# A change to a kernel

A Trainium2 kernel in Tile for eight cores. Each change is traced through the code before it is run; then its result is given, and at the end why.

## The inputs

From the reference program:

~~~python
D_MODEL = 2048
BATCH = 1
SEQ = 256
DEPTH = 4
GRID_W = 64
CTX_LEN = 256
N_MIXERS = 3
D_BRANCH = D_MODEL
NORM_EPS = 1e-6
FOURIER_GROUPS = 8
HEAD_DIM = 64
N_HEADS = D_BRANCH // HEAD_DIM
N_KV_HEADS = 4
GQA_GROUP = N_HEADS // N_KV_HEADS
WINDOW = 128
BLOCK = 128
BAND = 3 * BLOCK
ROPE_BASE = 10000.0
ATTN_SCALE = HEAD_DIM ** -0.5
NEG_INF = -1e30
ATTN_IN = (N_HEADS + 2 * N_KV_HEADS) * HEAD_DIM + D_BRANCH
CONV_WIDTH = 31
N_FOURIER_LAYERS = (DEPTH + 2) // 3
N_ATTN_LAYERS = (DEPTH + 1) // 3
N_CONV_LAYERS = DEPTH // 3
kernel_name = 'hybrid_fourier_window_conformer_dit'
_drawn_inputs = setup_float32
def setup_float32(seed: int = 0) -> dict:
    key = jax.random.key(0)
    ks = jax.random.split(key, 20)
    f32 = jnp.float32
    def nrm(k, shape, s):
        return jax.random.normal(k, shape, f32) * s
    d, e = D_MODEL, D_BRANCH
    return {
        'x': nrm(ks[0], (BATCH, SEQ, d), 1.0),
        'c': nrm(ks[1], (BATCH, d), 1.0),
        'ctx': nrm(ks[2], (BATCH, CTX_LEN, d), 1.0),
        'c_ctx': nrm(ks[3], (d,), 1.0),
        'norm_g': 1.0 + nrm(ks[4], (DEPTH, d), 0.05),
        'ada_w': nrm(ks[5], (DEPTH, d, 3 * d), 0.5 * d ** -0.5),
        'ada_b': nrm(ks[6], (DEPTH, 3 * d), 0.02),
        'four_w_in': nrm(ks[7], (N_FOURIER_LAYERS, d, 2 * e), d ** -0.5),
        'four_w_out': nrm(ks[8], (N_FOURIER_LAYERS, e, d), e ** -0.5),
        'attn_w_in': nrm(ks[9], (N_ATTN_LAYERS, d, ATTN_IN), d ** -0.5),
        'attn_sink': nrm(ks[10], (N_ATTN_LAYERS, N_HEADS), 0.5),
        'attn_w_out': nrm(ks[11], (N_ATTN_LAYERS, e, d), e ** -0.5),
        'conv_w_in': nrm(ks[12], (N_CONV_LAYERS, d, 3 * e), d ** -0.5),
        'conv_dw_w': nrm(ks[13], (N_CONV_LAYERS, CONV_WIDTH, e), CONV_WIDTH ** -0.5),
        'conv_dw_b': nrm(ks[14], (N_CONV_LAYERS, e), 0.02),
        'conv_ln_g': 1.0 + nrm(ks[15], (N_CONV_LAYERS, e), 0.05),
        'conv_ln_b': nrm(ks[16], (N_CONV_LAYERS, e), 0.02),
        'conv_w_out': nrm(ks[17], (N_CONV_LAYERS, e, d), e ** -0.5),
        'final_g': 1.0 + nrm(ks[18], (d,), 0.05),
    }
def setup_float32(seed=0):
    import zlib
    import numpy as np
    out = dict(_drawn_inputs(seed))
    spreads = {}
    factors = {'ctx': 4.026,
     'norm_g': 3.09,
     'ada_b': 2.86,
     'attn_sink': 64.0,
     'conv_dw_b': 8.0,
     'conv_ln_g': 7.604,
     'conv_ln_b': 25.312}
    for name, (base, spread) in spreads.items():
        noise = np.random.default_rng([zlib.crc32(name.encode()), seed]).standard_normal(out[name].shape)
        drawn = base * np.exp(spread * noise) if base else spread * noise
        out[name] = __import__('jax').numpy.asarray(drawn.astype(out[name].dtype))
    for name, factor in factors.items():
        out[name] = (out[name] * factor).astype(out[name].dtype)
    return out
def setup_inputs():
    return {k: jnp.asarray(v).astype(jnp.bfloat16) for k, v in setup_float32(0).items()}
~~~

## The kernel

This version passes the check below. Parts that the changes do not touch are left out, as marked.

~~~python
import numpy as np
import ml_dtypes
import concourse.bass as bass
from concourse import mybir
BF = mybir.dt.bfloat16
F32 = mybir.dt.float32
FR = mybir.dt.float32r
AF = mybir.ActivationFunctionType
ALU = mybir.AluOpType
AX = mybir.AxisListType
G = [list(range(8))]
D = 2048
T = 256
EPS = 1e-6
def input_shard_spec():
    return {}
def _consts():
    eye = np.eye(128)
    n = np.arange(256)
    ang = 2.0 * np.pi * ((n[:, None] * n[None, :]) % 256) / 256.0
    c, s = np.cos(ang) / 16.0, np.sin(ang) / 16.0
    cs = np.concatenate([c, s], axis=1)
    cs = cs[:128]
    t = np.arange(256)
    row, col = (t // 64).astype(np.float64), (t % 64).astype(np.float64)
# ... lines 26 to 28 left out
    cos, sin = np.tile(np.cos(a), (2, 1)), np.tile(np.sin(a), (2, 1))
# ... lines 30 to 63 left out
def kernel(tc, ins, outs):
# ... lines 65 to 74 left out
    ET = mybir.EngineType
# ... lines 76 to 84 left out
    ):
        def psa(shape=(128, 512), dt=F32):
            return ppa.tile(list(shape), dt, name="psa", tag="psa")
        def psb(shape=(128, 512), dt=F32):
            return ppb.tile(list(shape), dt, name="psb", tag="psb")
        def pso(shape=(128, 512), dt=F32):
            return ppo.tile(list(shape), dt, name="pso", tag="pso")
        def gt(name, shape, dt=BF):
            return gat.tile(shape, dt, name=name)
        XGx, XGc = gt("xgx", [128, 16 * 258]), gt("xgc", [128, 16 * 258])
        YGx, YGc = gt("ygx", [128, 16 * T]), gt("ygc", [128, 16 * T])
        def full(t, n):
            return t[:, 0 : 16 * n].rearrange("p (k f) -> p k f", k=16)
        def halves(t, n):
            return [
                t[:, 0 : 16 * n].rearrange("p (k f) -> p k f", k=16),
                t[:, 16 * n : 16 * (n + 128)].rearrange("p (k f) -> p k f", k=16),
            ]
# ... lines 103 to 107 left out
        OG = [YGc[:, h * 2048 : (h + 1) * 2048].rearrange("p (r f) -> p r f", r=8) for h in range(2)]
        shared = [XGx, XGc, YGx, YGc]
        def stat(name, n):
            t = gt(name, [128, 8, n], F32)
            shared.append(t)
            return t[:]
        SS0 = stat("ss0", 4)
        SCG = stat("scg", 2)
# ... lines 116 to 119 left out
        SSF = [stat(f"ssf{h}", 1) for h in range(2)]
        SHG = gt("shg", [128, 16, 4])
# ... lines 122 to 125 left out
        ):
            free_sems = list(cc.sems)
            def send(dst, src, pat):
                s = free_sems.pop(0)
                inc = cc.remote_dma_broadcast_einops(dst, src[:], remote_sem=s, repeat=pat)
                cc.wait_inc(s, inc, acquire=[dst])
            PK = "R p k f -> S p (R k) f"
            PM = "R p f -> S p R f"
            cb = per.tile([128, 384], BF, name="cb")
            cf = per.tile([128, 258], FR, name="cf")
            cst = per.tile([128, 1024], FR, name="cst")
            ropet = per.tile([128, 896], FR, name="ropet")
            rotb = per.tile([128, 384], BF, name="rotb")
            eye = cb[:, 0:128]
            vec = per.tile([32, 128], BF, name="vec")
            veca = per.tile([32, 128], BF, name="veca")
            vecb = per.tile([6, 128], BF, name="vecb")
            vec2 = per.tile([62, 128], BF, name="vec2")
            sinkb = per.tile([128, 4], F32, name="sinkb")
            nsink = per.tile([128, 4], F32, name="nsink")
            sink_bf = per.tile([128, 4], BF, name="sink_bf")
            gb_bf = per.tile([128, T], BF, name="gb_bf")
            fg_bf = per.tile([128, T], BF, name="fg_bf")
            xtok = [per.tile([128, 2, T], BF, name="xtokx"), per.tile([128, 2, T], BF, name="xtokc")]
            def off(base=0, w=256):
                return bass.ds(pid * w + base, w)
            def cols(ap, **kw):
                return ap.rearrange("a (k c) -> a k c", c=128)
            warm = per.tile([128, 1], F32, name="warm")
# ... lines 155 to 164 left out
            SYNC = mybir.DependencyInfo(mybir.DependencyClass.Sync, mybir.DependencyReason.DATA)
            pieces_of = {}
            lags = [4]
            def hold(unit, piece, inst):
                tc.add_manual_dep(pieces_of[unit][piece], inst.ins.name, SYNC, reason="the exchange goes ahead of this weight piece")
            def paced(unit, dst, src):
                lag = lags[0]
                i = sp.dma_start(out=dst, in_=src).ins
                pieces_of.setdefault(unit, []).append(i)
                if len(chain) >= lag:
                    tc.add_manual_dep(i, chain[-lag], SYNC, reason="few weight pieces in the DMA rings at a time")
                chain.append(i.name)
            def load(name, w, base, pieces=4):
                t = wp.tile([128, 16, 256], BF, name=name, tag="w")
                src = w.rearrange("(k p) c -> p k c", p=128)
                n = 16 // pieces
                for i in range(pieces):
                    paced(name, t[:, i * n : (i + 1) * n, :], src[:, i * n : (i + 1) * n, off(base)])
                units[name] = t
            def load_ada(l, w):
                load(f"{w}{l}", ins["ada_w"][l], {"sh": 0, "sc": 1, "gt": 2}[w] * D)
# ... lines 186 to 204 left out
            wkv = per.tile([128, 16, 128], BF, name="wkv")
# ... lines 206 to 229 left out
            load("wz3", ins["four_w_in"][1], D)
            load_ada(3, "gt")
            sp.dma_start(out=gb_bf[:], in_=ins["ada_b"][3][off(2 * D)].partition_broadcast(128))
            sp.dma_start(out=fg_bf[:], in_=ins["final_g"][off()].partition_broadcast(128))
            load("wo3", ins["four_w_out"][1], 0)
            CS = cst[:].rearrange("p (k c) -> p k c", k=2)
            COS, SIN = ropet[:, 0:256].bitcast(F32), ropet[:, 256:512].bitcast(F32)
            ROT, IDUP, RDUP = ropet[:, 512:640], ropet[:, 640:768], ropet[:, 768:896]
            MASK = [cb[:, 128:256], cb[:, 256:384]]
            SEL, SELB, EYER = cf[:, 0:2], cf[:, 2:130], cf[:, 130:258]
            EYEF = EYER.bitcast(F32)
            ones_bf = per.tile([128, 1], BF, name="ones_bf")
            ones_r = per.tile([128, 128], FR, name="ones_r")
            csil = per.tile([128, 16, 32], BF, name="csil")
            shp = per.tile([128, 16, 32], BF, name="shp")
            gpad = per.tile([128, 2, T + 30], BF, name="gpad")
            v.memset(ones_bf[:], 1.0)
            v.tensor_copy(ones_r[:], ones_bf[:, 0:1].to_broadcast([128, 128]))
            mhalf = per.tile([128, 4], F32, name="mhalf")
            v.memset(mhalf[:], -0.5)
            v.memset(csil[:], 0.0)
            v.memset(shp[:], 0.0)
            v.memset(gpad[:], 0.0)
            vc = per.tile([128, 40], F32, name="vc")
            pt = psb((128, 32), BF)
            pe.transpose(pt[:], vec[:], eye[0:32, 0:32])
            cs32 = per.tile([128, 32], F32, name="cs32")
            act.activation(cs32[:], pt[:], AF.Silu)
            for i in range(2):
                hi, src = csil[:, :, i], cs32[:, 16 * i : 16 * i + 16]
                v.tensor_copy(hi, src)
                v.tensor_tensor(out=csil[:, :, 2 + i], in0=src, in1=hi, op=ALU.subtract)
            pt = psb((128, 32), BF)
            pe.transpose(pt[:], veca[:], eye[0:32, 0:32])
            v.tensor_copy(vc[:, 0:32], pt[:])
            NG = vc[:, 0:8].rearrange("p (l k) -> p l k", l=4)
            AB = vc[:, 8:32].rearrange("p (l j k) -> p l j k", l=4, j=3)
            DWB, LNG, LNB = vc[:, 32:34], vc[:, 34:36], vc[:, 36:38]
            scb1 = per.tile([128, 4, 2], F32, name="scb1")
            v.tensor_scalar(out=scb1[:], in0=AB[:, :, 1, :], scalar1=1.0, scalar2=None, op0=ALU.add)
            xT = [per.tile([128, 2, T], F32, name="xTx"), per.tile([128, 2, T], F32, name="xTc")]
            def stream_in(s, pt):
                for k in range(2):
                    for b in range(2):
                        pe.transpose(pt[:, k, b * 128 : (b + 1) * 128], xtok[s][:, b, k * 128 : (k + 1) * 128], eye)
            ada = {}
            fin = {}
            def row_product(stat_cols, w, ev):
                pr = psb((128, 256))
                for k in range(16):
                    j = k % 4
                    pe.matmul(pr[32 * j : 32 * j + 32, :], stat_cols[:, k, :], w[:, k, :], start=(k < 4), stop=(k >= 12),
                              tile_position=(0, 32 * j))
                rows = sb.tile([128, 256], FR, name="rows", bufs=4)
                if ev == "v":
                    v.tensor_copy(rows[:], pr[:])
                else:
                    act.copy(rows[:], pr[:])
                return rows
            def row_cols(rows):
                pc = psb((128, 2, 2))
                for h in range(2):
                    pe.matmul(pc[:, h, :], rows[:, h * 128 : (h + 1) * 128], SEL, start=True, stop=True)
                return pc
            def ada_rows(l, w, ev="v"):
                return row_product(csil, units[f"{w}{l}"], ev)
            def ada_fin(l, w, rows, streams=None):
                if isinstance(rows, tuple):
                    pc, t = rows
                else:
                    pc = row_cols(rows)
                    t = per.tile([128, 2, 2], F32, name=f"ada_{w}{l}")
                j = {"sh": 0, "sc": 1, "gt": 2}[w]
                bias = scb1[:, l, :] if w == "sc" else AB[:, l, j, :]
                if streams is None:
                    streams = (0,) if l > 1 or (l == 1 and w == "gt") else (0, 1)
                for s in streams:
                    fin["last"] = v.tensor_tensor(out=t[:, s, :], in0=pc[:, :, s], in1=bias, op=ALU.add)
                    if w == "sc":
                        fin["last"] = v.tensor_tensor(out=t[:, s, :], in0=t[:, s, :], in1=NG[:, l, :], op=ALU.mult)
                ada[(w, l)] = t
                return pc, t
            HALF = [slice(0, 128), slice(128, 256)]
            ALL = slice(0, T)
            def stat_cols(dst, sq, h):
                p = psb((128, 2))
                for k in range(2):
                    pe.matmul(p[:], sq[:, k, h * 128 : (h + 1) * 128], ones_r[:, 0:2], start=(k == 0), stop=(k == 1))
                return v.tensor_copy(dst, p[:, 0:1])
            def rsqrt_d(tot, n):
                y = sb.tile([128, n], F32, name="rsq", bufs=6)
                e = sb.tile([128, n], F32, name="rse", bufs=6)
                v.tensor_scalar(out=e[:], in0=tot, scalar1=D * EPS, scalar2=None, op0=ALU.add)
                gp.tensor_tensor(out=y[:], in0=e[:], in1=mhalf[:, 0:n], op=ALU.pow)
                return y
            SQD = D ** 0.5
            def rms_cols(ss, n):
                tot = sb.tile([128, n], F32, name="tot", bufs=4)
                v.tensor_reduce(out=tot[:], in_=ss.rearrange("p r h -> p h r"), axis=AX.X, op=ALU.add)
                return rsqrt_d(tot[:], n)
            def bcast(colvals, scale):
                n = len(colvals)
                dgt = sb.tile([128, 512], FR, name="dgt", bufs=2)
                p = pso((128, n * 128))
                for i, cv in enumerate(colvals):
                    v.tensor_scalar(out=dgt[:, i * 128 : (i + 1) * 128], in0=EYEF, scalar1=cv, scalar2=scale[i], op0=ALU.mult, op1=ALU.mult)
                pe.matmul(p[:], ones_r[:], dgt[:, 0 : n * 128], start=True, stop=True)
                return p
            def rstd_bc(ss, n, dst, w=None):
                w = rms_cols(ss, n) if w is None else w
                p = bcast([w[:, i : i + 1] for i in range(n)], [SQD] * n)
                act.copy(dst, p[:])
            def proj(wt, b, xg, n, mid=None):
                p = psa((128, n))
                for k in range(16):
                    if mid and k in mid:
                        mid[k]()
                    pe.matmul(p[:], wt[:, k, b * 128 : (b + 1) * 128], xg[:, k, 0:n], start=(k == 0), stop=(k == 15))
                return p
            def bias_of(p, col, half=False):
                bt = sb.tile([128, 1], F32, name="bt", bufs=16)
                v.reduce_sum(out=bt[:], in_=p[:, col : col + 2], axis=AX.X)
                return bt
            def scaled(p, rstd):
                n = rstd.shape[-1]
                t = sb.tile([128, n], F32, name="scl", tag=f"scl{n}", bufs=7 if n == 256 else 4)
                v.tensor_tensor(out=t[:], in0=p[:, 0:n], in1=rstd, op=ALU.mult)
                return t
            def dft1(u, tb, uc, us):
                p = psa()
                for dk in range(2):
                    pe.matmul(p[:], u[:, dk, tb * 128 : (tb + 1) * 128], CS[:, dk, :], start=(dk == 0), stop=(dk == 1))
                v.tensor_copy(uc[:, tb, :], p[:, 0:256])
                act.mul(us[:, tb, :], p[:, 256:512], -1.0)
            def dft2(uc, us, b, tok):
                n = tok.stop - tok.start
                p = psa((128, n))
                for tk in range(2):
                    pe.matmul(p[:], uc[:, tk, b * 128 : (b + 1) * 128], CS[:, tk, tok.start : tok.stop], start=(tk == 0), stop=False)
                    pe.matmul(p[:], us[:, tk, b * 128 : (b + 1) * 128], CS[:, tk, 256 + tok.start : 256 + tok.stop], start=False, stop=(tk == 1))
                return p
            def four_y(uc, us, sz, tok, y):
                for b in range(2):
                    p = dft2(uc, us, b, tok)
                    i = v.tensor_tensor(out=y[:, b, :], in0=p[:], in1=sz[:, b, tok], op=ALU.mult)
                return i
            def msg(n):
                t = sb.tile([128, 2 * 258], BF, name="msg", tag="msg", bufs=6)
                return t[:, 0 : 2 * n].rearrange("p (k f) -> p k f", k=2)
            def smsg(n, dt=F32):
                return sb.tile([128, n], dt, name="smsg", tag=f"smsg{n}", bufs=4)
            def act_tile(name, tag):
                return sb.tile([128, 2, T], F32 if tag == "sz" else FR, name=name, tag=tag)
            def shift_cols(l, s, xm, n):
                sh = ada[("sh", l)][:, s, :]
                v.tensor_copy(xm[:, :, n], sh)
                v.tensor_tensor(out=xm[:, :, n + 1], in0=sh, in1=xm[:, :, n], op=ALU.subtract)
            def pre_x(l, s):
                a, g = ada[("sc", l + 1)], ada[("gt", l)]
                xa = sb.tile([128, 2, T], F32, name="xa", tag="xa")
                ga = sb.tile([128, 2], F32, name="ga")
                for k in range(2):
                    act.activation(xa[:, k, :], xT[s][:, k, :], AF.Identity, scale=a[:, s, k : k + 1])
                v.tensor_tensor(out=ga[:], in0=a[:, s, :], in1=g[:, s, :], op=ALU.mult)
                return xa, ga
            def squares(s, tok):
                n = tok.stop - tok.start
                if n == T:
                    sq = sb.tile([128, 2, T], F32, name="sq", tag="xa")[:].bitcast(FR)
                else:
                    sq = sb.tile([128, 2, n], FR, name="sq")[:]
                act.activation(sq, xT[s][:, :, tok], AF.Square)
                return sq
            dg = per.tile([128, 31, 2, 128], BF, name="dg")
            def taps(a, b, eng):
                for i in range(a, b):
                    if eng is v:
                        v.tensor_scalar(out=dg[:, i // 2, i % 2, :], in0=eye, scalar1=dwc[:, i : i + 1], scalar2=None, op0=ALU.mult)
                    else:
                        act.mul(dg[:, i // 2, i % 2, :], eye, dwc[:, i : i + 1])
            def heat(n):
                p = psa()
                for _ in range(n):
                    pe.matmul(p[:, 0:384], eye, cb[:], start=True, stop=True)
# ... lines 414 to 419 left out
            def x_in(b, ks):
                for k in ks:
                    pe.transpose(slots[k][:, b * 128 : (b + 1) * 128], xall[:, b, k * 128 : (k + 1) * 128], eye)
# ... lines 423 to 434 left out
            sgf = SCG.rearrange("p r k -> p (r k)")
            def scale_in(ks, eng):
                for k in ks:
                    if eng is v:
                        v.tensor_scalar(out=XG0[0][:, k, :], in0=slots[k], scalar1=sgf[:, k : k + 1], scalar2=None, op0=ALU.mult)
                    else:
                        act.mul(XG0[0][:, k, :], slots[k], sgf[:, k : k + 1])
            xm = msg(T)
            ssm = smsg(4)
            for s in (1, 0):
                for h in range(2):
                    junk = sb.tile([128, T], BF, name="raw")
# ... lines 447 to 452 left out
                i = v.tensor_scalar(out=xm[:, k, :], in0=pts[1][:, k, :], scalar1=ada[("sc", 0)][:, 1, k : k + 1], scalar2=None, op0=ALU.mult)
# ... lines 454 to 460 left out
            dwc = per.tile([128, 62], F32, name="dwc")
# ... lines 462 to 473 left out
            rs0 = sb.tile([128, 2, T], F32, name="rs0", tag="rs", bufs=1)
# ... lines 475 to 487 left out
            def z0(s, b):
                return scaled(proj(units["wz0"], b, XG0[s], T), rs0[:, s, :])
            zt = [z0(0, 0)]
            rows = ada_rows(0, "sh")
            shm = sb.tile([128, 2, 4], BF, name="shm")
            def shifts():
                ada_fin(0, "sh", rows)
                sh = ada[("sh", 0)]
                v.tensor_copy(shm[:, :, 0:2], sh[:].rearrange("p s k -> p k s"))
                v.tensor_tensor(out=shm[:, :, 2:4], in0=sh[:].rearrange("p s k -> p k s"), in1=shm[:, :, 0:2], op=ALU.subtract)
                send(SHG[:], shm, PK)
# ... lines 499 to 503 left out
            b0 = per.tile([128, 2, 2, 2], F32, name="b0")
# ... lines 505 to 507 left out
            def biases():
                v.tensor_copy(b0[:, 0, :, :], row_cols(rows)[:])
                v.tensor_copy(b0[:, 1, :, :], row_cols(rz)[:])
# ... lines 511 to 541 left out
            def out_block(l, s, wo, yg, tok, pre, xm, b):
                xa, ga = pre
                n = tok.stop - tok.start
                p = proj(wo, b, yg, n)
                return lambda: (
                    v.scalar_tensor_tensor(out=xm[:, b, 0:n], in0=p[:], scalar=ga[:, b : b + 1], in1=xa[:, b, tok], op0=ALU.mult, op1=ALU.add),
                    v.scalar_tensor_tensor(out=xT[s][:, b, tok], in0=p[:], scalar=ada[("gt", l)][:, s, b : b + 1],
                                           in1=xT[s][:, b, tok], op0=ALU.mult, op1=ALU.add),
                )[0]
# ... lines 551 to 565 left out
            sqc = squares(1, ALL)
            act.activation(warm[:], warm[:], AF.Exp)
            taps(54, 62, act)
            rs1 = sb.tile([128, 2, T], F32, name="rs1", tag="rs", bufs=1)
            kvb = act_tile("kvb", "u")[:].rearrange("p a b -> p (a b)")
            def kv(s, p):
                bt = bias_of(p, T)
                t = scaled(p, rs1[:, s, :])
                act.activation(kvb[:, s * 256 : (s + 1) * 256], t[:], AF.Identity, bias=bt[:])
            p = proj(wkv, 0, XG1[0], 258)
            ssm = smsg(2)
# ... lines 577 to 582 left out
            qb = act_tile("qb", "uc")
            qr = act_tile("qr", "us")
            K = act_tile("K", "u")[:].rearrange("p a b -> p (a b)")
            V = per.tile([128, 4, 64], BF, name="V")
            def qproj(b, p):
                bt = bias_of(p, T)
                t = scaled(p, rs1[:, 0, :])
                act.activation(qb[:, b, :], t[:], AF.Identity, bias=bt[:])
                t1 = sb.tile([128, T], F32, name="t1")
                gp.tensor_tensor(out=t1[:], in0=qb[:, b, :], in1=COS, op=ALU.mult)
                return t1
            def qrope(b, t1):
                p = psb((128, T))
                pe.matmul(p[:], ROT, qb[:, b, :], start=True, stop=True)
                t2 = sb.tile([128, T], F32, name="t2")
                v.tensor_tensor(out=t2[:], in0=p[:], in1=SIN, op=ALU.mult)
                v.tensor_tensor(out=qr[:, b, :], in0=t1[:], in1=t2[:], op=ALU.add)
            v.tensor_copy(ropet[:, 512:896], rotb[:])
            pq0 = proj(units["wq1"], 0, XG1[0], 258)
            pq1 = proj(units["wq1"], 1, XG1[0], 258, {2: lambda: rstd_bc(None, 2, rs1[:, 0, :], w1x)})
            kv(0, p)
            w1c = rms_cols(SS1[1], 2)
            t1 = sb.tile([64, T], FR, name="t1k", bufs=1)
            t2 = sb.tile([64, T], FR, name="t2k", bufs=1)
# ... lines 607 to 609 left out
            tq1 = qproj(1, pq1)
            pk = psa()
            def ropes():
                pe.matmul(pk[:, 0:256], IDUP[0:64], t1[:], start=True, stop=False)
                pe.matmul(pk[:, 0:256], RDUP[0:64], t2[:], start=False, stop=True)
                act.copy(K[:, 0:256], pk[:, 0:256])
                qrope(0, tq0)
            p = proj(wkv, 0, XG1[1], 258, {7: lambda: rstd_bc(None, 2, rs1[:, 1, :], w1c), 11: ropes})
            kv(1, p)
            qrope(1, tq1)
            pv = psb((128, 4, 64))
            sz1 = act_tile("sz1", "sz")
            def zpost(b, p):
                bt = bias_of(p, T)
                hb = sb.tile([128, 1], F32, name="hb", bufs=4)
                v.tensor_scalar(out=hb[:], in0=bt[:], scalar1=0.5, scalar2=None, op0=ALU.mult)
                t = scaled(p, rs1[:, 0, :])
                th = sb.tile([128, T], F32, name="thz", tag="t1")
                zb = sb.tile([128, T], F32, name="zb", tag="t2")
                def acts():
                    act.activation(th[:], t[:], AF.Tanh, bias=hb[:], scale=0.5)
                    act.activation(zb[:], t[:], AF.Identity, bias=bt[:])
                def finish():
                    gp.tensor_scalar(out=th[:], in0=th[:], scalar1=1.0, scalar2=None, op0=ALU.add)
                    gp.tensor_tensor(out=sz1[:, b, :], in0=th[:], in1=zb[:], op=ALU.mult)
                return acts, finish
            v.tensor_copy(sinkb[:], sink_bf[:])
            v.tensor_scalar(out=nsink[:], in0=sink_bf[:], scalar1=-1.0, scalar2=None, op0=ALU.mult)
            def kvc_out():
                pe.matmul(pk[:, 256:512], IDUP[0:64], kvb[0:64, 256:512], start=True, stop=True)
                for c in range(4):
                    pe.matmul(pv[:, c, :], kvb[64:128, c * 128 : (c + 1) * 128], IDUP[64:128, 64:128], start=True, stop=True)
                act.copy(K[:, 256:512], pk[:, 256:512])
                v.tensor_scalar(out=V[:], in0=pv[:], scalar1=0.5, scalar2=None, op0=ALU.mult)
            pz0 = proj(units["wz1"], 0, XG1[0], 258, {11: kvc_out})
            mx = per.tile([128, 8], F32, name="mx")
            nm = per.tile([128, 8], F32, name="nm")
            rsum = per.tile([128, 8], F32, name="rsum")
            es = per.tile([128, 8], F32, name="es")
            den = per.tile([128, 8], F32, name="den")
            rcp = per.tile([128, 8], F32, name="rcp")
            po = pso((128, 8, 64))
            Ps, PTs = {}, {}
            ymA = [msg(128), msg(128)]
            qps = {}
            def qk(u):
                q, h = u // 4, u % 4
                blk, hf = h // 2, (h % 2) * 64
                p = psa()
                pe.matmul(p[:], qr[hf : hf + 64, blk, HALF[q]], K[hf : hf + 64, :], start=True, stop=False)
                pe.matmul(p[:, (1 - q) * 128 : (2 - q) * 128], eye, MASK[q], start=False, stop=True)
                qps[u] = p
            def mxm(u):
                v.reduce_max(out=mx[:, u : u + 1], in_=qps[u][:], axis=AX.X)
            def nmx(u):
                h = u % 4
                v.scalar_tensor_tensor(out=nm[:, u : u + 1], in0=mx[:, u : u + 1], scalar=-0.125, in1=nsink[:, h : h + 1], op0=ALU.mult, op1=ALU.min)
            def ex(u):
                P = sb.tile([128, 512], BF, name="P", bufs=4)
                act.activation(P[:], qps[u][:], AF.Exp, bias=nm[:, u : u + 1], scale=0.125, accum_out=rsum[:, u : u + 1])
                Ps[u] = P
            def tr(u, eng=None):
                pt = psb((128, 4, 128), BF)
                for c in range(4):
                    pe.transpose(pt[:, c, :], Ps[u][:, c * 128 : (c + 1) * 128], eye)
                PT = sb.tile([128, 4, 128], BF, name="PT", bufs=3)
                if u not in (1, 3, 6):
                    v.tensor_copy(PT[:], pt[:])
                else:
                    act.copy(PT[:], pt[:])
                PTs[u] = PT
            def pvm(u):
                for c in range(4):
                    pe.matmul(po[:, u, :], PTs[u][:, c, :], V[:, c, :], start=(c == 0), stop=(c == 3))
            def norm_a(q):
                r = slice(q * 4, q * 4 + 4)
                v.tensor_tensor(out=es[:, r], in0=sinkb[:], in1=nm[:, r], op=ALU.add)
                act.activation(es[:, r], es[:, r], AF.Exp)
            def norm_b(q):
                r = slice(q * 4, q * 4 + 4)
                v.tensor_tensor(out=den[:, r], in0=rsum[:, r], in1=es[:, r], op=ALU.add)
                v.reciprocal(rcp[:, r], den[:, r])
            def oscale(q):
                ob = sb.tile([128, 4, 64], BF, name="ob")
                v.tensor_tensor(out=ob[:], in0=po[:, q * 4 : q * 4 + 4, :], in1=rcp[:, q * 4 : q * 4 + 4].unsqueeze(2).to_broadcast([128, 4, 64]), op=ALU.mult)
                return ob
            def ytr(q, ob):
                pt = psb((128, 2, 128), BF)
                for blk in range(2):
                    pe.transpose(pt[:, blk, :], ob[:, 2 * blk : 2 * blk + 2, :].rearrange("p a d -> p (a d)"), eye)
                i = v.tensor_tensor(out=ymA[q][:], in0=pt[:], in1=sz1[:, :, HALF[q]], op=ALU.mult)
                send(YG1[q], ymA[q], PK)
                return i
            def row_mm(l, w):
                pr = psb((128, 256))
                for k in range(16):
                    j = k % 4
                    pe.matmul(pr[32 * j : 32 * j + 32, :], csil[:, k, :], units[f"{w}{l}"][:, k, :], start=(k < 4), stop=(k >= 12),
                              tile_position=(0, 32 * j))
                return pr
            def row_ev(pr):
                rows = sb.tile([128, 256], FR, name="rows", bufs=4)
                act.copy(rows[:], pr[:])
                return rows
            def z1_part(a, b):
                w = units["wz1"]
                for k in range(a, b):
                    pe.matmul(pz1[:], w[:, k, 128:256], XG1[0][:, k, 0:258], start=(k == 0), stop=(k == 15))
            def row_mm(l, w):
                pr = psb((128, 256))
                for k in range(16):
                    j = k % 4
                    pe.matmul(pr[32 * j : 32 * j + 32, :], csil[:, k, :], units[f"{w}{l}"][:, k, :], start=(k < 4), stop=(k >= 12),
                              tile_position=(0, 32 * j))
                return pr
            def row_ev(pr):
                rows = sb.tile([128, 256], FR, name="rows", bufs=4)
                act.copy(rows[:], pr[:])
                return rows
            qk(0)
            za0, zf0 = zpost(0, pz0)
            mxm(0), nmx(0), qk(1)
            pz1 = psa((128, 258))
            rows = {}
            for s in range(10):
                if s + 2 < 8:
                    qk(s + 2)
                if s + 1 < 8:
                    mxm(s + 1)
                if s < 8:
                    ex(s)
                if s == 7:
                    norm_a(1)
                if 1 <= s <= 8:
                    tr(s - 1)
                if s + 1 < 8:
                    nmx(s + 1)
                if s >= 2:
                    pvm(s - 2)
                if s == 0:
                    za0()
                    z1_part(0, 5)
                elif s == 1:
                    z1_part(5, 10)
                    zf0()
                elif s == 2:
                    z1_part(10, 16)
                    za1, zf1 = zpost(1, pz1)
                elif s == 3:
                    za1()
                    norm_a(0)
                    pr = row_mm(1, "gt")
                elif s == 4:
                    rows["gt"] = row_ev(pr)
                    zf1()
                    pr = row_mm(2, "sc")
                elif s == 5:
                    rows["sc"] = row_ev(pr)
                    norm_b(0)
                    ob0 = oscale(0)
                elif s == 6:
                    pr = row_mm(2, "sh")
                    ytr(0, ob0)
                    ada_fin(1, "gt", rows["gt"])
                    ada_fin(2, "sc", rows["sc"])
                elif s == 7:
                    rows["sh"] = row_ev(pr)
                elif s == 8:
                    norm_b(1)
            act.activation(warm[:], warm[:], AF.Silu)
            ob1 = oscale(1)
            ytr(1, ob1)
            pre2 = pre_x(1, 0)
            def mods2():
                ada_fin(2, "sh", rows["sh"])
                return pre2
            def advance(l, wo, YG, XG, SS, mods):
                xms = [msg(130), msg(128)]
                def evac(b, h, p):
                    xa, ga = pre
                    v.scalar_tensor_tensor(out=xms[h][:, b, 0:128], in0=p[:], scalar=ga[:, b : b + 1], in1=xa[:, b, HALF[h]], op0=ALU.mult, op1=ALU.add)
                    v.scalar_tensor_tensor(out=xT[0][:, b, HALF[h]], in0=p[:], scalar=ada[("gt", l)][:, 0, b : b + 1],
                                           in1=xT[0][:, b, HALF[h]], op0=ALU.mult, op1=ALU.add)
                p = proj(wo, 0, YG[0], 128)
                pre = mods()
# ... lines 795 to 797 left out
                send(XG[0], xms[0], PK)
                sqa = squares(0, HALF[0])
                evac(0, 1, proj(wo, 0, YG[1], 128))
                p = proj(wo, 1, YG[1], 128)
# ... lines 802 to 806 left out
            def stat_send(dst, sq):
                m = smsg(1)
                i = stat_cols(m[:, 0:1], sq, 0)
                send(dst, m, PM)
                return i
            nxt = {}
            def first_blocks(w, XG, SS, h, rs, late, early=True):
                n = 130 if h == 0 else 128
                if h == 1:
# ... lines 816 to 831 left out
            rs2 = per.tile([128, 2, 128], F32, name="rs2")
            ba, bg, bz = {}, {}, {}
            def gproj(h, late):
# ... lines 835 to 837 left out
                for b in range(2):
                    p = ps[b]
                    if h == 0:
                        bg[b] = sb.tile([128, 1], F32, name="hb", bufs=4)
                        v.tensor_scalar(out=bg[b][:], in0=bias_of(p, 128)[:], scalar1=0.5, scalar2=None, op0=ALU.mult)
                    t = scaled(p, rs2[:, h, :])
                    th = sb.tile([128, 128], F32, name="th", bufs=4)
                    act.activation(th[:], t[:], AF.Tanh, bias=bg[b][:], scale=0.5)
                    ths.append(th)
                for b in range(2):
# ... lines 848 to 853 left out
                    ab = sb.tile([128, 128], F32, name="ab", bufs=2)
# ... lines 855 to 857 left out
            def zproj2(h, b):
                n = 130 if h == 0 else 128
                p = proj(units["wz2"], b, XG2[h], n)
                def post():
                    if h == 0:
                        bz[b] = bias_of(p, 128)
                    t = scaled(p, rs2[:, h, :])
                    act.activation(sz2[:, b, HALF[h]], t[:], AF.Silu, bias=bz[b][:])
                return post
            yb = act_tile("yb", "uc")
            ysq = act_tile("ysq", "us")
            def conv(h, mid=None):
                for b in range(2):
                    p = psa((128, 128))
                    for k in range(31):
                        if mid and b == 1 and k == 16:
                            mid()
                        pe.matmul(p[:], dg[:, k, b, :], gpad[:, b, k + h * 128 : k + h * 128 + 128], start=(k == 0), stop=(k == 30))
                    act.activation(yb[:, b, HALF[h]], p[:], AF.Identity, bias=DWB[:, b : b + 1])
                    act.activation(ysq[:, b, HALF[h]], p[:], AF.Square, bias=DWB[:, b : b + 1])
            def ln_send(h):
                m = smsg(2)
                stat_cols(m[:, 0:1], yb, h)
                i = stat_cols(m[:, 1:2], ysq, h)
                send(ST2[h], m, PM)
                return i
            def ln_cols(h):
                tot = sb.tile([128, 2], F32, name="lt")
                nmean = sb.tile([128, 1], F32, name="nmean")
                ve = sb.tile([128, 1], F32, name="lve")
                mw = sb.tile([128, 1], F32, name="mw")
# ... lines 889 to 892 left out
                def fin():
                    v.tensor_tensor(out=mw[:], in0=w[:], in1=nmean[:], op=ALU.mult)
                    return [w[:], mw[:]]
                return fin
            ymC = [msg(128), msg(128)]
            def ln_norm(h, cv):
                p = bcast(cv, [SQD, SQD])
                e = sb.tile([128, 2, 128], F32, name="lne", bufs=1)
                f = sb.tile([128, 2, 128], F32, name="lnf", bufs=1)
                sl = sb.tile([128, 2, 128], F32, name="lns", bufs=1)
                for b in range(2):
                    v.tensor_tensor(out=e[:, b, :], in0=yb[:, b, HALF[h]].bitcast(F32), in1=p[:, 0:128], op=ALU.mult)
                for b in range(2):
                    v.tensor_tensor(out=f[:, b, :], in0=e[:, b, :], in1=p[:, 128:256], op=ALU.add)
                    act.activation(sl[:, b, :], f[:, b, :], AF.Silu, scale=LNG[:, b : b + 1], bias=LNB[:, b : b + 1])
                return sl
            def ln_out(h, sl):
                for b in range(2):
                    v.tensor_tensor(out=ymC[h][:, b, :], in0=sl[:, b, :], in1=sz2[:, b, HALF[h]], op=ALU.mult)
                send(YG2[h], ymC[h], PK)
# ... lines 913 to 937 left out
            def mods3():
                ada_fin(3, "sh", r2)
                return pre3
            late = (advance(2, units["wo2"], YG2, XG3, SS3, mods3), ("gt3", 0))
            rs3 = per.tile([128, 2, 128], F32, name="rs3")
# ... lines 943 to 946 left out
            b3 = {}
            def ev3(p, nm, fn, dst, h, b):
                if h == 0:
                    b3[nm, b] = bias_of(p, 128)
                t = scaled(p, rs3[:, h, :])
                act.activation(dst[:, b, HALF[h]], t[:], fn, bias=b3[nm, b][:])
            def u_in(h, late):
                ps = first_blocks(units["wu3"], XG3, SS3, h, rs3, late)
                for b in range(2):
                    ev3(ps[b], "u", AF.Identity, u3, h, b)
            def z_in(h, b):
                ev3(proj(units["wz3"], b, XG3[h], 130 if h == 0 else 128), "z", AF.Silu, sz3, h, b)
# ... lines 959 to 977 left out
            xres = sb.tile([128, 2, T], F32, name="xres", tag="xa")
            act.copy(xres[:], xp[:])
            x4 = act_tile("x4", "sz")
            gbc = per.tile([128, T], F32, name="gbc")
# ... lines 982 to 984 left out
            def last(h):
# ... lines 986 to 988 left out
                t = sb.tile([128, T], F32, name="fo")
                v.tensor_tensor(out=t[:], in0=p[:], in1=gbc[:], op=ALU.mult)
                v.tensor_tensor(out=x4[:, h, :], in0=t[:], in1=xres[:, h, :], op=ALU.add)
                sq = sb.tile([128, T], BF, name="fsq", bufs=1)
# ... lines 993 to 995 left out
                raw = sb.tile([128, T], BF, name="raw")
                v.scalar_tensor_tensor(out=raw[:], in0=x4[:, h, :], scalar=SQD, in1=fg_bf[:], op0=ALU.mult, op1=ALU.mult)
                send(OG[h], raw, PM)
            def store(h, rst):
                v.tensor_scalar(out=OG[h][:, 0:6, :], in0=OG[h][:, 0:6, :], scalar1=rst[:], scalar2=None, op0=ALU.mult)
                act.mul(OG[h][:, 6:8, :], OG[h][:, 6:8, :], rst[:])
                sp.dma_start(out=out[0, h * 128 : (h + 1) * 128, :].rearrange("t (r f) -> t r f", r=8), in_=OG[h])
# ... lines 1003 to 1008 left out
~~~

## The check

Each version is built for the chip and then run in the instruction-level simulator with its race detector on. The run must end, and the outputs must be finite and agree with the reference within bounds. A version can fail by a data race, a semaphore race, a deadlock, NaN or inf, wrong values, a read of memory that it has not written, or a refusal by the build. The simulator fills memory that was never written with NaN and refuses most reads of bytes that still belong to an earlier tile. Tile gives a tile its slot at its first write; tiles of one tag take their slots in the order in which the code first writes them, while other ready work may be reordered; a deadlock over slots is found when the kernel is built.

## Change 1, to the kernel above

~~~diff
--- before.py
+++ after.py
@@ -244,6 +244,8 @@
             shp = per.tile([128, 16, 32], BF, name="shp")
             gpad = per.tile([128, 2, T + 30], BF, name="gpad")
             v.memset(ones_bf[:], 1.0)
+            onesb = per.tile([128, 128], BF, name="onesb")
+            v.memset(onesb[:], 1.0)
             v.tensor_copy(ones_r[:], ones_bf[:, 0:1].to_broadcast([128, 128]))
             mhalf = per.tile([128, 4], F32, name="mhalf")
             v.memset(mhalf[:], -0.5)
@@ -583,7 +585,8 @@
             qb = act_tile("qb", "uc")
             qr = act_tile("qr", "us")
             K = act_tile("K", "u")[:].rearrange("p a b -> p (a b)")
-            V = per.tile([128, 4, 64], BF, name="V")
+            V = per.tile([128, 4, 65], BF, name="V")
+            v.memset(V[:, :, 64:65], 1.0)
             def qproj(b, p):
                 bt = bias_of(p, T)
                 t = scaled(p, rs1[:, 0, :])
@@ -622,8 +625,8 @@
             def zpost(b, p):
                 bt = bias_of(p, T)
                 hb = sb.tile([128, 1], F32, name="hb", bufs=4)
+                t = scaled(p, rs1[:, 0, :])
                 v.tensor_scalar(out=hb[:], in0=bt[:], scalar1=0.5, scalar2=None, op0=ALU.mult)
-                t = scaled(p, rs1[:, 0, :])
                 th = sb.tile([128, T], F32, name="thz", tag="t1")
                 zb = sb.tile([128, T], F32, name="zb", tag="t2")
                 def acts():
@@ -634,64 +637,81 @@
                     gp.tensor_tensor(out=sz1[:, b, :], in0=th[:], in1=zb[:], op=ALU.mult)
                 return acts, finish
             v.tensor_copy(sinkb[:], sink_bf[:])
-            v.tensor_scalar(out=nsink[:], in0=sink_bf[:], scalar1=-1.0, scalar2=None, op0=ALU.mult)
+            v.tensor_scalar(out=nsink[:], in0=sink_bf[:], scalar1=-8.0, scalar2=None, op0=ALU.mult)
             def kvc_out():
                 pe.matmul(pk[:, 256:512], IDUP[0:64], kvb[0:64, 256:512], start=True, stop=True)
                 for c in range(4):
                     pe.matmul(pv[:, c, :], kvb[64:128, c * 128 : (c + 1) * 128], IDUP[64:128, 64:128], start=True, stop=True)
                 act.copy(K[:, 256:512], pk[:, 256:512])
-                v.tensor_scalar(out=V[:], in0=pv[:], scalar1=0.5, scalar2=None, op0=ALU.mult)
+                v.tensor_scalar(out=V[:, :, 0:64], in0=pv[:], scalar1=0.5, scalar2=None, op0=ALU.mult)
             pz0 = proj(units["wz1"], 0, XG1[0], 258, {11: kvc_out})
             mx = per.tile([128, 8], F32, name="mx")
+            nmb = per.tile([128, 8], BF, name="nmb")
             nm = per.tile([128, 8], F32, name="nm")
-            rsum = per.tile([128, 8], F32, name="rsum")
             es = per.tile([128, 8], F32, name="es")
             den = per.tile([128, 8], F32, name="den")
             rcp = per.tile([128, 8], F32, name="rcp")
-            po = pso((128, 8, 64))
-            Ps, PTs = {}, {}
+            nmd = [sb.tile([128, 4, 128], BF, name="P", bufs=2) for _ in range(2)]
             ymA = [msg(128), msg(128)]
-            qps = {}
-            def qk(u):
-                q, h = u // 4, u % 4
-                blk, hf = h // 2, (h % 2) * 64
-                p = psa()
-                pe.matmul(p[:], qr[hf : hf + 64, blk, HALF[q]], K[hf : hf + 64, :], start=True, stop=False)
-                pe.matmul(p[:, (1 - q) * 128 : (2 - q) * 128], eye, MASK[q], start=False, stop=True)
-                qps[u] = p
-            def mxm(u):
-                v.reduce_max(out=mx[:, u : u + 1], in_=qps[u][:], axis=AX.X)
-            def nmx(u):
-                h = u % 4
-                v.scalar_tensor_tensor(out=nm[:, u : u + 1], in0=mx[:, u : u + 1], scalar=-0.125, in1=nsink[:, h : h + 1], op0=ALU.mult, op1=ALU.min)
-            def ex(u):
-                P = sb.tile([128, 512], BF, name="P", bufs=4)
-                act.activation(P[:], qps[u][:], AF.Exp, bias=nm[:, u : u + 1], scale=0.125, accum_out=rsum[:, u : u + 1])
-                Ps[u] = P
-            def tr(u, eng=None):
-                pt = psb((128, 4, 128), BF)
-                for c in range(4):
-                    pe.transpose(pt[:, c, :], Ps[u][:, c * 128 : (c + 1) * 128], eye)
-                PT = sb.tile([128, 4, 128], BF, name="PT", bufs=3)
-                if u not in (1, 3, 6):
-                    v.tensor_copy(PT[:], pt[:])
-                else:
-                    act.copy(PT[:], pt[:])
-                PTs[u] = PT
-            def pvm(u):
-                for c in range(4):
-                    pe.matmul(po[:, u, :], PTs[u][:, c, :], V[:, c, :], start=(c == 0), stop=(c == 3))
-            def norm_a(q):
+            qps, pst, PTs, pos = {}, {}, {}, {}
+            def qk(q, blk):
+                ps = [psa(), psa()]
+                for i in range(2):
+                    hf = slice(i * 64, i * 64 + 64)
+                    pe.matmul(ps[i][:], qr[hf, blk, HALF[q]], K[hf, :], start=True, stop=False)
+                for i in range(2):
+                    pe.matmul(ps[i][:, (1 - q) * 128 : (2 - q) * 128], eye, MASK[q], start=False, stop=True)
+                    qps[q, 2 * blk + i] = ps[i]
+            def mxm(q, h):
+                v.reduce_max(out=mx[:, 4 * q + h : 4 * q + h + 1], in_=qps[q, h][:], axis=AX.X)
+            def nmx(q, blk):
+                r = slice(4 * q + 2 * blk, 4 * q + 2 * blk + 2)
+                v.scalar_tensor_tensor(out=nmb[:, r], in0=mx[:, r], scalar=-1.0, in1=nsink[:, 2 * blk : 2 * blk + 2], op0=ALU.mult, op1=ALU.min)
+                v.tensor_copy(nm[:, r], nmb[:, r])
+            def nmdiag(q, blk):
+                for h in (2 * blk, 2 * blk + 1):
+                    v.tensor_scalar(out=nmd[q][:, h, :], in0=eye, scalar1=nm[:, 4 * q + h : 4 * q + h + 1], scalar2=None, op0=ALU.mult)
+            HP = [slice(0, 64), slice(64, 128)]
+            def kq(q, cp, mk):
+                ps = [mk((128, 2, 2, 128)), mk((128, 2, 2, 128))]
+                for c in range(2):
+                    ck = 2 * cp + c
+                    for i in range(2):
+                        pe.matmul(ps[i][:, c, :, :], K[HP[i], ck * 128 : ck * 128 + 128], qr[HP[i], :, HALF[q]], start=(c == 0), stop=False)
+                if cp == 0:
+                    for sw in range(2):
+                        for i in range(2):
+                            r = HP[i]
+                            pe.matmul(ps[i ^ sw][:, 1 - q, :, r], MASK[q][r, :], eye[r, r].unsqueeze(1).to_broadcast([64, 2, 64]), start=False, stop=False)
+                pst[q, cp] = ps
+            def kq_max(q, cp):
+                ps = pst[q, cp]
+                for sw in range(2):
+                    for c in range(2):
+                        for i in range(2):
+                            r = HP[i]
+                            pe.matmul(ps[i ^ sw][:, c, :, r], onesb[r, :], nmd[q][r, (i ^ sw) :: 2, r], start=False, stop=(sw == 1 and c == 1))
+            def ex(q, cp, i):
+                P = sb.tile([128, 2, 2, 128], BF, name="PT", bufs=5)
+                act.activation(P[:], pst[q, cp][i][:], AF.Exp, scale=0.125)
+                PTs[q, cp, i] = P
+            def pvm(q, mk):
+                pos[q] = mk((128, 4, 65))
+                for h in range(4):
+                    for c in range(4):
+                        pe.matmul(pos[q][:, h, :], PTs[q, c // 2, h % 2][:, c % 2, h // 2, :], V[:, c, :], start=(c == 0), stop=(c == 3))
+            def sink_a(q):
                 r = slice(q * 4, q * 4 + 4)
-                v.tensor_tensor(out=es[:, r], in0=sinkb[:], in1=nm[:, r], op=ALU.add)
+                v.scalar_tensor_tensor(out=es[:, r], in0=nm[:, r], scalar=0.125, in1=sinkb[:], op0=ALU.mult, op1=ALU.add)
+            def sink_b(q):
+                r = slice(q * 4, q * 4 + 4)
                 act.activation(es[:, r], es[:, r], AF.Exp)
-            def norm_b(q):
+            def oscale(q):
                 r = slice(q * 4, q * 4 + 4)
-                v.tensor_tensor(out=den[:, r], in0=rsum[:, r], in1=es[:, r], op=ALU.add)
+                v.tensor_tensor(out=den[:, r], in0=pos[q][:, :, 64], in1=es[:, r], op=ALU.add)
                 v.reciprocal(rcp[:, r], den[:, r])
-            def oscale(q):
                 ob = sb.tile([128, 4, 64], BF, name="ob")
-                v.tensor_tensor(out=ob[:], in0=po[:, q * 4 : q * 4 + 4, :], in1=rcp[:, q * 4 : q * 4 + 4].unsqueeze(2).to_broadcast([128, 4, 64]), op=ALU.mult)
+                v.tensor_tensor(out=ob[:], in0=pos[q][:, :, 0:64], in1=rcp[:, r].unsqueeze(2).to_broadcast([128, 4, 64]), op=ALU.mult)
                 return ob
             def ytr(q, ob):
                 pt = psb((128, 2, 128), BF)
@@ -715,70 +735,71 @@
                 w = units["wz1"]
                 for k in range(a, b):
                     pe.matmul(pz1[:], w[:, k, 128:256], XG1[0][:, k, 0:258], start=(k == 0), stop=(k == 15))
-            def row_mm(l, w):
-                pr = psb((128, 256))
-                for k in range(16):
-                    j = k % 4
-                    pe.matmul(pr[32 * j : 32 * j + 32, :], csil[:, k, :], units[f"{w}{l}"][:, k, :], start=(k < 4), stop=(k >= 12),
-                              tile_position=(0, 32 * j))
-                return pr
-            def row_ev(pr):
-                rows = sb.tile([128, 256], FR, name="rows", bufs=4)
-                act.copy(rows[:], pr[:])
-                return rows
-            qk(0)
+            rows = {}
+            qk(0, 0)
             za0, zf0 = zpost(0, pz0)
-            mxm(0), nmx(0), qk(1)
+            za0()
+            qk(0, 1)
+            mxm(0, 0)
             pz1 = psa((128, 258))
-            rows = {}
-            for s in range(10):
-                if s + 2 < 8:
-                    qk(s + 2)
-                if s + 1 < 8:
-                    mxm(s + 1)
-                if s < 8:
-                    ex(s)
-                if s == 7:
-                    norm_a(1)
-                if 1 <= s <= 8:
-                    tr(s - 1)
-                if s + 1 < 8:
-                    nmx(s + 1)
-                if s >= 2:
-                    pvm(s - 2)
-                if s == 0:
-                    za0()
-                    z1_part(0, 5)
-                elif s == 1:
-                    z1_part(5, 10)
-                    zf0()
-                elif s == 2:
-                    z1_part(10, 16)
-                    za1, zf1 = zpost(1, pz1)
-                elif s == 3:
-                    za1()
-                    norm_a(0)
-                    pr = row_mm(1, "gt")
-                elif s == 4:
-                    rows["gt"] = row_ev(pr)
-                    zf1()
-                    pr = row_mm(2, "sc")
-                elif s == 5:
-                    rows["sc"] = row_ev(pr)
-                    norm_b(0)
-                    ob0 = oscale(0)
-                elif s == 6:
-                    pr = row_mm(2, "sh")
-                    ytr(0, ob0)
-                    ada_fin(1, "gt", rows["gt"])
-                    ada_fin(2, "sc", rows["sc"])
-                elif s == 7:
-                    rows["sh"] = row_ev(pr)
-                elif s == 8:
-                    norm_b(1)
+            z1_part(0, 8)
+            mxm(0, 1)
+            nmx(0, 0)
+            kq(0, 0, psb)
+            mxm(0, 2)
+            nmdiag(0, 0)
+            z1_part(8, 16)
+            zf0()
+            mxm(0, 3)
+            nmx(0, 1)
+            nmdiag(0, 1)
+            qk(1, 0)
+            kq_max(0, 0)
+            sink_a(0)
+            za1, zf1 = zpost(1, pz1)
+            ex(0, 0, 0)
+            kq(0, 1, psb)
+            kq_max(0, 1)
+            ex(0, 0, 1)
+            mxm(1, 0)
+            qk(1, 1)
+            mxm(1, 1)
+            nmx(1, 0)
+            ex(0, 1, 0)
+            mxm(1, 2)
+            nmdiag(1, 0)
+            ex(0, 1, 1)
+            sink_b(0)
+            kq(1, 0, psa)
+            mxm(1, 3)
+            nmx(1, 1)
+            nmdiag(1, 1)
+            pvm(0, pso)
+            kq_max(1, 0)
+            ex(1, 0, 0)
+            kq(1, 1, psa)
+            kq_max(1, 1)
+            ob0 = oscale(0)
+            ex(1, 0, 1)
+            sink_a(1)
+            ex(1, 1, 0)
+            ex(1, 1, 1)
+            sink_b(1)
+            za1()
+            zf1()
+            pr = row_mm(1, "gt")
+            rows["gt"] = row_ev(pr)
+            ytr(0, ob0)
+            pr = row_mm(2, "sc")
+            rows["sc"] = row_ev(pr)
+            pvm(1, psb)
             act.activation(warm[:], warm[:], AF.Silu)
             ob1 = oscale(1)
+            pr = row_mm(2, "sh")
             ytr(1, ob1)
+            rows["sh"] = row_ev(pr)
+            ada_fin(1, "gt", rows["gt"])
+            ada_fin(2, "sc", rows["sc"])
             pre2 = pre_x(1, 0)
             def mods2():
                 ada_fin(2, "sh", rows["sh"])
~~~

### Trace

1. The hunks, in order.
 - New `onesb` (`per`, [128,128] bf16, 256 B per partition), memset to 1.
 - `V` grows from 64 to 65 columns per chunk; column 64 is memset to 1.
 - `zpost`: `scaled` moves ahead of `hb`.
 - `nsink` scale goes from -1 to -8. `kvc_out` writes `V[:, :, 0:64]`.
 - `rsum`, the single `po` and the P transposes go. `nmb` (bf16) and `nmd` (tag "P", 2 slots) come in.
 - `qk` now makes two `psa` banks per call. `kq`/`kq_max` build transposed scores in pairs of banks from `psb` or `psa`. `ex` writes tag "PT" (5 slots). `pvm` takes a bank from `pso` or `psb`.
 - The duplicate `row_mm`/`row_ev` go; the step loop becomes a straight list.

2. `V`: does every byte have a writer before `pvm`? `v.memset(V[:, :, 64:65], 1.0)` writes column 64 and `v.tensor_scalar(out=V[:, :, 0:64], ...)` writes the rest, scaled by 0.5. The ones column stays 1, so column 64 of the product is the plain row sum that `rsum` used to hold. All bytes are covered.

3. Are the score units consistent? `nmb = min(-mx, -8*sink)` is in raw units. `ex` uses `scale=0.125` on score plus nm, and the sink uses `0.125*nm + sinkb`. The bf16 rounding of nm is shared by `nmd` and `es` through `v.tensor_copy(nm[:, r], nmb[:, r])`, so it cancels in the ratio. The values agree.

4. `kq` shapes, q=0, cp=0. `ps[i]` is [128,2,2,128] fp32 = 2048 B, one bank. For c=0, i=0, lhsT is `K[0:64, 0:128]` and rhs is `qr[0:64, :, 0:128]` (64×2×128); the output is `ps[0][:,0,:,:]`, 256 columns, with `start=True`. For c=1, `start=False` lands in columns 256..511, whose bits the first matmul cleared, so it overwrites; the Trainium skill's PSUM page gives this rule. For cp=1 the last chunk is `K[.., 384:512]`. No stale sum remains.

5. Mask and maximum indices. The mask goes into chunk `1 - q`, always inside cp=0: out[key, query] = MASK[query, key] for query in `r`. Over sw and i the pairs (bank, half) are (0,lo), (1,hi), (1,lo), (0,hi), so all are covered. `nmd[q][r, (i ^ sw) :: 2, r]` picks heads i' and i'+2, and bank i' holds heads 2*blk+i'. `pvm` reads `PTs[q, c // 2, h % 2][:, c % 2, h // 2, :]`, the same mapping. For h=3, c=3 that is bank 1, chunk 1, blk 1. The numbers come out right.

6. PT slots: the first five `ex` take (0,0,0), (0,0,1), (0,1,0), (0,1,1) and (1,0,0). The sixth, `ex(1, 0, 1)`, needs a slot that `pvm(0, pso)` frees, and that call is written earlier and depends on q=0 work alone. `nmd` has two tiles for two slots. No cycle.

7. PSUM slots. The pool counts are in left-out lines. The `psa` order is pz0, four qk banks, pz1, four qk banks, four kq banks. Every release comes from `zpost`, `mxm` or `ex`, each depending only on matmuls of its own bank or earlier ones. For example, `kq(1, 1, psa)` waits at worst on `ex(1,0,*)`, which needs only `kq_max(1, 0)` and, for a PT slot, `pvm(0, pso)`, both written before it. In `psb`, `kq(0, 1, psb)` waits at worst on `ex(0,0,*)`, which needs `kq_max(0, 0)`, also earlier. No loop of waits follows from the printed lines.

8. Operand rules. `pos[q][:, :, 64]` is one PSUM input beside `es` in SBUF, which is legal for VectorE. `ex` reads 512 fp32 of PSUM and writes bf16 to SBUF. No GpSimd operand is in PSUM. `ytr(0, ob0)` reads `sz1` after `zf1()` in the code. These are in order.

9. Row tiles: can two TensorE writes to one bank overlap? The contraction here is 64 rows, so `HP[0]` and `HP[1]` sit in different row groups. In the first loop of `kq`, i=0 writes `ps[0]` and i=1 writes `ps[1]`: one bank per row tile.

10. The mask loop by hand, q=0:
 - A: sw=0,i=0, rows 0–63, bank `ps[0]`.
 - B: sw=0,i=1, rows 64–127, bank `ps[1]`.
 - C: sw=1,i=0, rows 0–63, `ps[i ^ sw]` = `ps[1]`.
 - D: sw=1,i=1, rows 64–127, bank `ps[0]`.

 B and C are neighbours on the queue, in different row tiles, and write the same bank in all four quadrants. B starts close behind A, so C can start as A's rows finish streaming while B is still writing. Does queue order close it? The Trainium skill's PSUM page says different row tiles may not access one bank at the same time and that software must synchronise them; its measured case raises a collision at four or more fp32 columns per matmul. Each of these writes 2×64 = 128 columns. In-order start and completion does not keep the two write streams apart.

11. Does Tile close it? Its dependency rule gives two instructions of TensorE queue order only, and excepts exactly this case: row tiles into one bank need separate tiles. No line in `kq` puts another engine's access between B and C. The suspicion stays open.

12. `kq_max` repeats it. The last sw=0 trip (c=1,i=1) writes `ps[1]` from rows 64–127; the next (sw=1,c=0,i=0) writes `ps[1]` from rows 0–63. It happens in all four calls: (0,0), (0,1), (1,0) and (1,1).

13. Did the earlier code contain this pattern? The old `qk` followed a 64-row product by a mask with the full 128-row `eye`, which occupies every row group and so cannot run beside the half-height one. The new `qk` does the same: each bank gets one half-height write and then a full-height one. `kvc_out` uses rows 0–63 into `pk` and rows 64–127 into `pv`, two banks. Bank sharing between row tiles is new with this change.

14. Weighing. Values, slots, first writes and operand rules hold on the printed lines. The open fault is the unordered pair of row-tile writes to one bank in `kq`'s mask loop, met first at `kq(0, 0, psb)` and repeated in each `kq_max`. It is present in the instruction order on every schedule that keeps these matmuls adjacent. What remains uncertain is whether the detector treats back-to-back matmuls of two row tiles as overlapping. The forecast is a PSUM bank conflict reported as a race.

Verdict before the run: it fails with a data race (chance of passing: 35 in 100).

### Result

The version failed with a data race.

~~~text
concourse.bass_interp.WorkerRaceCondition: Worker process crashed during simulation: 1 (exit code 1), 2 (exit code 1), 4 (exit code 1), 5 (exit code 1), 6 (exit code 1), 7 (exit code 1), 8 (exit code 1)
Worker 1 raised bass_rust.PsumBankConflict: PSUM bank conflict (core 0): PE WRITE(psb_1256) and the earlier PE WRITE(psb_1256) both use PSUM bank 4, partitions 0-31, and nothing orders them: the earlier instruction is PE instruction #956 and engine PE is only synchronized with PE instructions through #924. PSUM collision: two Tensor Engine matmuls from different row tiles (stationary operands at SBUF partitions 64 and 0, tiling mode 64x128) write the same PSUM bank quadrant (partitions 0-127 and 0-127) without ordering. The PE array runs different row tiles of one tiling mode concurrently; on  [cut]
Prior Instruction I-1262 :  PE Matmult out=[dt.float32@psb_1256_set+320:[[512, 128], [128, 2], [1, 64]]] in=[dt.bfloat16@cb_144_set+24640:[[384, 64], [0, 2], [1, 64]], dt.bfloat16@cb_144_set+24704:[[384, 64], [1, 128]]] start_tensor_calc=False stop_tensor_calc=False tile_size=(64, 128) tile_position=(64, 0) ldweights=False  layer=timed_kernel
Current Instruction I-1263 :  PE Matmult out=[dt.float32@psb_1256_set+256:[[512, 128], [128, 2], [1, 64]]] in=[dt.bfloat16@cb_144_set:[[384, 64], [0, 2], [1, 64]], dt.bfloat16@cb_144_set+128:[[384, 64], [1, 128]]] start_tensor_calc=False stop_tensor_calc=False tile_size=(64, 128) tile_position=(0, 0) ldweights=False  layer=timed_kernel
Prior Instruction Traceback:
File "kernel.py", line 748, in kernel
kq(0, 0, psb)
File "kernel.py", line 685, in kq
pe.matmul(ps[i ^ sw][:, 1 - q, :, r], MASK[q][r, :], eye[r, r].unsqueeze(1).to_broadcast([64, 2, 64]), start=False, stop=False)
~~~

## Trying a fix

Step 10 found this fault: PE I-1262 (`tile_position=(64, 0)`) and I-1263 (`(0, 0)`) are its B and C, both in `psb_1256`, bank 4. Step 12 names the same slip in `kq_max`. A repair must give both additions a single full-height row tile.

~~~diff
--- before.py
+++ after.py
@@ -680,16 +680,12 @@
                         pe.matmul(ps[i][:, c, :, :], K[HP[i], ck * 128 : ck * 128 + 128], qr[HP[i], :, HALF[q]], start=(c == 0), stop=False)
                 if cp == 0:
-                    for sw in range(2):
-                        for i in range(2):
-                            r = HP[i]
-                            pe.matmul(ps[i ^ sw][:, 1 - q, :, r], MASK[q][r, :], eye[r, r].unsqueeze(1).to_broadcast([64, 2, 64]), start=False, stop=False)
+                    for i in range(2):
+                        pe.matmul(ps[i][:, 1 - q, :, :], MASK[q], eye.unsqueeze(1).to_broadcast([128, 2, 128]), start=False, stop=False)
                 pst[q, cp] = ps
             def kq_max(q, cp):
                 ps = pst[q, cp]
-                for sw in range(2):
-                    for c in range(2):
-                        for i in range(2):
-                            r = HP[i]
-                            pe.matmul(ps[i ^ sw][:, c, :, r], onesb[r, :], nmd[q][r, (i ^ sw) :: 2, r], start=False, stop=(sw == 1 and c == 1))
+                for c in range(2):
+                    for i in range(2):
+                        pe.matmul(ps[i][:, c, :, :], onesb[:], nmd[q][:, i::2, :], start=False, stop=(c == 1))
             def ex(q, cp, i):
                 P = sb.tile([128, 2, 2, 128], BF, name="PT", bufs=5)
~~~

Each score bank now gets half-height writes from one row tile and then full-height ones, the pattern that `qk` uses. The added diagonal blocks hold zeros off the diagonal, so the sums stay the same, and 256 columns fit one matmul. Slots and space are unchanged. The race stopped the earlier run before its later `kq_max` calls and the output comparison, so an error in values or in the order of later phases may still show; passing is likelier. Chance of passing: 82 in 100.

The patched version passed the check.

The run confirms that the patched order passes the detector, with outputs in bounds and no slot deadlock; it was not run on a chip. The patch cures the fault and gives up the overlap of the two row halves in the mask and maximum sums, while the products in `kq` keep theirs. Both edits ran together, so the one in `kq_max` is not proven alone. The word "must" above was too strict: a wait that orders the second row tile's write after the first would also be a repair. The printed lines show no further place to mend.

## Why change 1 failed

The deciding rule is on the Trainium skill's PSUM page: different row tiles may not write one bank at the same time, and software must order them. Before the change, a bank written at half height in `qk` was next written by the mask over all 128 rows of `eye`, which shares row groups with either half. The fault is real on a chip too: the page measured error 1004 at four or more fp32 columns per matmul, far fewer than here.

The trace in hindsight. Step 10 decided it, and step 11 ruled out Tile's ordering. Step 7 is partly a guess, since the pool counts stand on left-out lines; the patched version shows that those slots and the shapes of steps 4 and 6 build. The doubt in step 14, whether the detector counts back-to-back matmuls of two row tiles, is settled: it does. Step 12's conflict in `kq_max` was never reached by a run, and the patched version no longer holds that order.

To carry over. When a change splits a TensorE contraction into row tiles, list for each PSUM bank and quadrant the row tile of every matmul into it, and look for two different row tiles of one tiling mode, neighbours or not, even at disjoint columns, with nothing but queue order between them.
